# A change to a kernel

A Trainium2 kernel in raw Bass. Each change is traced through the code before it is run; then its result is given, and at the end why.

## The inputs

From the reference program:

~~~python
D_MODEL = 1024
BATCH = 1
SEQ = 512
DEPTH = 1
D_MIX = D_MODEL
D_S5 = D_MIX // 2
S5_GROUP = 16
N_S5_GROUPS = D_S5 // S5_GROUP
S5_STATE = 64
D_GDN = D_MIX - D_S5
GDN_HEAD_DIM = 128
N_GDN_HEADS = D_GDN // GDN_HEAD_DIM
CONV_WIDTH = 4
CHUNK = 64
D_IN = D_S5 + 4 * D_GDN + 2 * N_GDN_HEADS
N_EXPERT_GROUPS = 4
EXPERTS_PER_GROUP = 8
N_EXPERTS = N_EXPERT_GROUPS * EXPERTS_PER_GROUP
TOP_K_IN_GROUP = 2
D_EXPERT = D_MODEL // 4
N_MOD = 6
EPS = 1e-6
POOL_WIDTH = D_MODEL // 2
POOL_GROUPS = 4
POOL_GROUP_DIM = POOL_WIDTH // POOL_GROUPS
POOL_WINDOWS = (2, 4, 8, 16)
LRU_WIDTH = D_MODEL
LRU_HEADS = 16
LRU_HEAD_DIM = LRU_WIDTH // LRU_HEADS
RG_C = 8.0
IN_COLS = POOL_WIDTH + 2 * LRU_WIDTH + 2 * D_MODEL
N_GROUPS = 4
EXP_PER_GROUP = 4
N_EXP = N_GROUPS * EXP_PER_GROUP
TOP_K = 2
D_EXPERT_2 = D_MODEL // 2
_drawn_inputs = setup_inputs
def setup_inputs(seed=0):
    out = dict(first_inputs(seed))
    for name, value in second_inputs(seed + 1).items():
        if name != "x":
            out[name + "_2"] = value
    return out
def setup_inputs(seed=0):
    import zlib
    import numpy as np
    out = dict(_drawn_inputs(seed))
    spreads = {}
    factors = {'norm1_g': 4.548,
     'norm2_g': 3.514,
     'lam_re': 200.0,
     'lam_im': 3.611,
     'log_step': 3.437,
     's5_b_re': 6.56,
     's5_b_im': 21.31,
     's5_c_re': 4.607,
     's5_c_im': 21.588,
     'w_glu': 4.769,
     'b_glu': 55.818,
     'gdn_norm_g': 5.109,
     'norm1_g_2': 3.65,
     'pool_scale_2': 4.949,
     'conv_b_2': 2.999,
     'rg_b_r_2': 32.185,
     'rg_b_i_2': 8.0,
     'norm2_g_2': 2.743,
     'router_group_b_2': 5.149,
     'router_expert_b_2': 24.968,
     'norm_f_g_2': 22.9}
    for name, (base, spread) in spreads.items():
        noise = np.random.default_rng([zlib.crc32(name.encode()), seed]).standard_normal(out[name].shape)
        drawn = base * np.exp(spread * noise) if base else spread * noise
        out[name] = jnp.asarray(drawn.astype(out[name].dtype))
    for name, factor in factors.items():
        out[name] = (out[name] * factor).astype(out[name].dtype)
    return out
~~~

## The kernel

This version passes the check below. Parts that the changes do not touch are left out, as marked.

~~~python
from contextlib import ExitStack
import concourse.bass as bass
from concourse import mybir
F32 = mybir.dt.float32
I32 = mybir.dt.int32
U32 = mybir.dt.uint32
ALU = mybir.AluOpType
ACT = mybir.ActivationFunctionType
AX = mybir.AxisListType
P = 128
T = 512
NT = T // P
D = 1024
KD = D // P
HALF = 512
# ... lines 16 to 18 left out
CH = 64
# ... lines 20 to 25 left out
COLS = [("c", 8), ("s5_d", 4), ("b_glu", 4), ("conv_w", 48), ("gdn_g", 1), ("lam_re", 16), ("lam_im", 16),
# ... lines 27 to 38 left out
PRA0 = 29
PRB0 = 30
# ... lines 41 to 43 left out
RING = 4
# ... lines 45 to 51 left out
class Experts:
    def __init__(self, tag, NE, NG, EG, HV, F, runs, slots, early, later, router, bias, gu, dn, gate, x_rows, y_rows,
                 got, stored, got_over, stored_over, gu_ready, dn_ready, up, down, back, KEPT, homes, in_turn):
        self.tag, self.NE, self.NG, self.EG, self.HV, self.F = tag, NE, NG, EG, HV, F
        self.slots, self.early, self.later, self.router, self.bias, self.gu, self.dn, self.gate = slots, early, later, router, bias, gu, dn, gate
# ... lines 57 to 60 left out
        self.scratch = offset_of("b_re")
# ... lines 62 to 67 left out
        rows = [tiles[4 * i:4 * i + 4] for i in range(self.NP)]
        self.units = [(x, v) for row in rows for x in dict.fromkeys(row) if x < F for v in range(HV)][0:NU]
        self.steps, self.last, self.ups, self.downs = [], [], [], []
# ... lines 71 to 75 left out
        self.last = [0] * len(self.units)
        for row in rows:
            width = width_of(row)
            for v in range(HV):
                pieces = []
                for x in dict.fromkeys(row):
                    n = self.units.index((x, v))
                    self.last[n] = len(self.steps)
                    first = 32 * row.index(x)
# ... lines 85 to 117 left out
class Steps:
    def __init__(self, eng, sem):
        self.eng, self.sem, self.n = eng, sem, 0
    def mark(self, ins):
        ins.then_inc(self.sem, 1)
        self.n = self.n + 1
        return self.n
    def link(self, ins):
        self.eng.wait_ge(self.sem, self.mark(ins))
# ... lines 127 to 148 left out
class Stream:
    def __init__(self, m, src):
        self.m, self.src, self.stop = m, src, len(src)
# ... lines 152 to 167 left out
    def wait(self, pe, n):
        pe.wait_ge(self.m.w_ready[n % RING], self.loads(n))
    def free(self, ins, n):
        ins.then_inc(self.m.w_free[n % RING], 1)
    def wait_used(self, eng, n):
        eng.wait_ge(self.m.w_free[n % RING], self.frees(n))
# ... lines 174 to 177 left out
def token_mixer(nc, m, d, s5, g):
    with ExitStack() as ctx:
        sem = lambda name: ctx.enter_context(nc.semaphore(f"s5_{name}"))
        buf = m.spare.rearrange("p (n t) -> p n t", n=4)
        by_time = lambda ap: ap.rearrange("p (j n) -> p n j", j=4)
        ps = m.mix_ps
        to_row, back, states, y_ps = ps[:, 4:8, :], ps[:, 4, :], ps[:, 5:7, :], ps[:, 7, :]
        mm, copied, term, conv, sil = (sem(n) for n in ("mm", "copied", "term", "conv", "sil"))
        gm, gp, gf, gev, own = (sem(n) for n in ("gm", "gp", "gf", "gev", "own"))
        to_rows, rows, bu, rotated, x_out, y_mm, gel, to_ch, ch = \
# ... lines 188 to 193 left out
        free, state = s5.c_pow[:].rearrange("p i r c -> p (i r c)"), s5.x[:]
# ... lines 195 to 219 left out
        gates = m.gates[:].rearrange("p (t n) -> p t n", t=NT)
# ... lines 221 to 226 left out
        cmr, cx, w_ev, upd, done, zs = (sem(n) for n in ("cmr", "cx", "wev", "upd", "done", "zs"))
# ... lines 228 to 231 left out
        part = m.big[:, 2560:3584].rearrange("p (r n) -> p r n", r=2)
# ... lines 233 to 251 left out
        par, const, c_done, cb_done, fold_ready = sem("par"), sem("const"), sem("cact"), sem("cbc"), sem("fold")
# ... lines 253 to 267 left out
        with nc.Block() as block:
# ... lines 269 to 291 left out
            def _(pool):
# ... lines 293 to 326 left out
                for r in range(4):
                    rows = slice(32 * r, 32 * r + 32)
                    for j in range(4):
                        to = s5.perm[rows, j, :].rearrange("p (g j h) -> p g j h", g=2, j=4)[:, :, j, :]
# ... lines 331 to 351 left out
            def _(dve):
# ... lines 353 to 356 left out
                pairs = lambda ap: ap.rearrange("p (i n) -> p i n", i=4)
# ... lines 358 to 468 left out
                for k in (3, 2, 1):
                    end = times_power(lambda r: bin_t[:, :, r, G16 * (3 - k):G16 * (4 - k)], bb[0], bb[1], k, False)
# ... lines 471 to 519 left out
                for j in range(4):
                    o = s5.taps[:, :, G16 * j:CH]
                    end = stt(o, lags[:, :, 0:CH - G16 * j], sel[:, 0, j:j + 1], o, ALU.mult, ALU.add)
# ... lines 523 to 544 left out
                def bounded(t):
                    rows = h4(ps[:, 4 + 3 * (t % 2), :])
# ... lines 547 to 570 left out
                def update(i):
                    lv, t = steps[i]
                    dve.wait_ge(upd, i + 1)
                    b = ps[:, 4 + i % 3, :]
                    if lv < 5:
                        both = xx[:, t].rearrange("p x h n -> p (x h n)")
                        tt(both, both, b, ALU.subtract).then_inc(done, 1)
                    else:
                        tt(xx[:, t, 1], xx[:, t, 1], h4(b[:, 256:512]), ALU.subtract).then_inc(done, 1)
                        dve.wait_ge(done, i + 1)
                        c = slice(4 * t, 4 * t + 4)
                        st.link(tt(xx[:, t, 0], xx[:, t, 1], over(BETA[:, c], CH), ALU.mult))
                        tt(xx[:, t, 1], xx[:, t, 1], over(BG[:, c], CH), ALU.mult).then_inc(xs, 1)
# ... lines 584 to 597 left out
                def gate(t):
# ... lines 599 to 698 left out
            def _(act):
# ... lines 700 to 713 left out
                def silu(n):
                    act.wait_ge(conv, n + 1)
                    to, o = (channels(n), channels(n, tap_sum(n))) if n < 8 else (tap_sum(n), tap_sum(n))
# ... lines 717 to 749 left out
                own = Steps(act, act_own)
# ... lines 751 to 928 left out
            def _(pe):
# ... lines 930 to 1050 left out
                def first(i):
# ... lines 1052 to 1065 left out
                def second(i):
# ... lines 1067 to 1070 left out
                    for h in range(NH):
                        n, n2 = slice(h * CH, h * CH + CH), slice(256 + h * CH, 256 + h * CH + CH)
# ... lines 1073 to 1158 left out
                def mixed(q, lo, hi):
                    if lo == 4:
                        m.stream.wait(pe, OUT0 + q)
# ... lines 1162 to 1211 left out
                def modulation(n):
                    m.stream.wait(pe, ADA0 + n)
# ... lines 1214 to 1219 left out
                    for a4 in range(4):
                        g, cols = slice(32 * a4, 32 * a4 + 32), slice(a4 * P, (a4 + 1) * P)
# ... lines 1222 to 1224 left out
                def late_part(i):
                    h, j = i // 4, i % 4
                    m.stream.wait(pe, LATE[i])
# ... lines 1228 to 1385 left out
def load_first(sp, m, c, parts):
    for n, part in parts:
        e, v = c.units[n]
        if part != "down":
            load_up(sp, m, c, n, e * c.HV + v)
        if part != "up":
            load_down(sp, m, c, n, e * c.HV + v)
def mix_and_route(nc, m, c, chunk0, gate, scale, shift, g_src, mixer, ctx, x):
    NE, NG, EG, F, NR, NP = c.NE, c.NG, c.EG, c.F, c.NR, c.NP
    NL, NS = NG + NE, NP + EXTRA
    sem = lambda name: ctx.enter_context(nc.semaphore(f"{c.tag}r_{name}"))
    sb = lambda name, shape, dt=F32: ctx.enter_context(nc.sbuf_tensor(f"{c.tag}r_{name}", shape, dt))
    ps = x.ps
    mm, sc, ev, kept, sq, inv, root = (sem(n) for n in ("mm", "sc", "ev", "kept", "sq", "inv", "root"))
    a_ready, tr, ev_a, ev_v, flat_lg, lg_out, logit, g_in = \
        (sem(n) for n in ("a", "tr", "eva", "evv", "lt", "lo", "lg", "gin"))
    rows_in = [sem(f"rows{t}") for t in range(NT)]
    late, rk_r = sem("late"), sem("rk")
    ready, both_r, count, small, spread, rank, hot, table, own, ex_r, wide_r, order_ps = \
        (sem(n) for n in ("ready", "both", "cnt", "small", "spread", "rank", "hot", "tab", "own", "ex", "wide", "ord"))
    first_hot, half = sem("fhot"), sem("half")
    a_done, chosen, own_t = x.exps, x.chosen, sem("ownt")
    shift_ps, shift_r, shift_rows, w_r = (sem(n) for n in ("shps", "shr", "shrow", "wr"))
    tmp = m.mods[:, 0:D].rearrange("p (q n) -> p q n", q=2)
    at_par = m.par[:, c.scratch:c.scratch + D]
# ... lines 1411 to 1417 stand in the diff
    rk = sb("rk", [P, NT, NE])
    slots, both, oh = sb("slots", [P, NT, NE]), sb("both", [P, NT, NE]), sb("oh", [P, NT, 2, NE])
    gpen = sb("gpen", [P, NT, NG])
    w_lg = at(m.par, c.router).rearrange("p (k n) -> p k n", k=KD)
    cols = m.route_cols
    crow = c.bias
    if shift is not None:
# ... lines 1425 to 1434 left out
    nth, of_first = sb("nth", [P, NT]), m.t_row[:].rearrange("p (t n) -> p t n", t=NT)
# ... lines 1436 to 1444 left out
    flat = lambda ap: ap.rearrange("p a b -> p (a b)")
# ... lines 1446 to 1451 left out
    begun = 2 if gate is not None else 0
    bank_of = lambda n: 2 + n if n < begun else n % 2
    def product_of(eng, n):
        if begun <= n < 6:
            eng.wait_ge(mm, n - begun + 1)
        elif n >= 6:
            m.stream.wait_used(eng, chunk0 + n % 2)
    def sync(sp):
# ... lines 1460 to 1466 stand in the diff
                m.stream.wait_used(sp, chunk0)
                m.stream.wait_used(sp, chunk0 + 1)
                load_first(sp, m, c, c.later)
            else:
                sp.wait_ge(a_ready, 2 * t + 2)
                sp.dma_start(c.x_rows[t * P:(t + 1) * P, :], a[t]).then_inc(rows_in[t], 16)
# ... lines 1473 to 1478 stand in the diff
                                    (steps4[:], [[P, 4]], 0, 0)):
            pool.iota(ap, pat, base=base, channel_multiplier=chan, allow_small_or_imprecise_dtypes=True).then_inc(ready, 1)
        for e in range(NE):
            pool.memset(where[:, 0, e:e + 1], float(c.base[e])).then_inc(ready, 1)
            pool.memset(where[:, 1, e:e + 1], float(c.cap[e])).then_inc(ready, 1)
        pool.wait_ge(chosen, 1)
        for t in range(NT):
            pool.wait_ge(rows_in[t], 16)
        gather(pool, m, c, 1)
    def tensor(pe):
        def product(n, k0=0, k1=KD):
            t, q = n // 2, n % 2
            if t == 0 and k0 == 0:
                m.stream.wait(pe, chunk0 + q)
            if n >= begun + 2 and k0 == 0:
# ... lines 1494 to 1501 stand in the diff
                return
            if t == NT - 1:
                m.stream.free(last, chunk0 + q)
            else:
                last.then_inc(mm, 1)
# ... lines 1507 to 1515 left out
        def logits(t):
# ... lines 1517 to 1520 left out
            for k in range(KD):
                if k % 4 == 0:
                    pe.wait_ge((ev_a, ev_v)[k // 4], t + 1)
                last = pe.matmul(ps[0:NL, 4, 0:P], w_lg[:, k, :], m.y_t[:, k, t * P:(t + 1) * P], start=(k == 0),
# ... lines 1525 to 1536 left out
        def keep_clock(bank, *widths):
            for n in widths:
                pe.matmul(ps[:, bank, 0:n], m.ident[:], m.x[:, 0, 0:n], start=True, stop=True)
# ... lines 1540 to 1558 left out
        if shift is not None:
            for k in range(KD):
                last = pe.matmul(ps[0:NL, 4, 256:257], w_lg[:, k, :], cols[:, 1, k:k + 1], start=(k == 0), stop=(k == KD - 1))
            last.then_inc(shift_ps, 1)
        product(2)
        if shift is not None:
# ... lines 1565 to 1579 left out
        keep_clock(1, HALF)
# ... lines 1581 to 1593 left out
        pe.matmul(flat(base_at), m.ones[0:NE, :], flat(wide[:, 0:2, :]), start=True, stop=True).then_inc(spread, 1)
# ... lines 1595 to 1598 left out
    def table_products(pe):
        pe.wait_ge(wide_r, 3)
        pe.matmul(flat(ends_at), m.ones[0:NE, :], flat(wide[:, 3:5, :]), start=True, stop=True)
        pe.wait_ge(hot, 2)
        for i in range(2 * NT):
            last = pe.matmul(pt, roh[:, i, :], joh[:, i, :], start=(i == 0), stop=(i == 2 * NT - 1))
        last.then_inc(table, 1)
    def scalar(act):
# ... lines 1607 to 1612 stand in the diff
            act.wait_ge(ev, 2 * t + 2)
            act.activation(a[t], m.x[:, t, :], ACT.Square, accum_out=m.ss[:, t:t + 1]).then_inc(sq, 1)
            if t < NT - 1:
                root_of(t)
            act.wait_ge(tr, 2 * t + 1)
            act.activation(m.y_t[:, 0:4, t * P:(t + 1) * P], ps[:, 2, :].rearrange("p (k n) -> p k n", k=4), ACT.Copy)\
               .then_inc(ev_a, 1)
            if t == NT - 1:
                root_of(t)
            act.wait_ge(flat_lg, t + 1)
            if t:
                act.wait_ge(logit, t)
            act.activation(flat_t[:], ps[0:NL, 4, 0:P], ACT.Copy).then_inc(lg_out, 1)
        act.wait_ge(a_ready, 2 * NT)
        act.dma_start(c.x_rows[(NT - 1) * P:, :], a[NT - 1]).then_inc(rows_in[NT - 1], 16)
        act.wait_ge(rank, NT)
        act.wait_ge(first_hot, NT)
        act.activation(rk[:], pr, ACT.Copy).then_inc(rk_r, 1)
        act.wait_ge(rows_in[2], 16)
        for h in range(2):
            act.wait_ge((half, x.tr)[h], 1)
            act.activation(x.xt[:, 4 * h:4 * h + 4, :], ps[:, h, :].rearrange("p (k n) -> p k n", k=4), ACT.Copy)\
               .then_inc((x.xa, x.xd)[h], 1)
        act.wait_ge(late, NT)
        act.activation(gex[:], gex[:], ACT.Exp).then_inc(a_done, 1)
        act.activation(E2, DV, ACT.Exp).then_inc(a_done, 1)
    def vector(dve):
        st = Steps(dve, own)
        tt, ts, stt, red = dve.tensor_tensor, dve.tensor_scalar, dve.scalar_tensor_tensor, dve.tensor_reduce
        def add_product(n):
            t, q = n // 2, n % 2
            product_of(dve, n)
            x = m.x[:, t, q * HALF:(q + 1) * HALF]
            y = ps[:, bank_of(n), :]
            if gate is not None:
# ... lines 1648 to 1650 left out
                tt(y, ps[:, bank_of(n), :], gate[:, q * HALF:(q + 1) * HALF], ALU.mult).then_inc(sc, 1)
# ... lines 1652 to 1668 left out
        def turned(t):
            dve.wait_ge(tr, 2 * t + 2)
            dve.tensor_copy(m.y_t[:, 4:8, t * P:(t + 1) * P], ps[:, 3, :].rearrange("p (k n) -> p k n", k=4)).then_inc(ev_v, 1)
# ... lines 1672 to 1699 left out
        def late_of(t):
            of = lambda ap: ap[:, t:t + 1]
            st.link(ts(gex[:, t, :], lg[:, t, 0:NG], of(GMAX), None, ALU.subtract))
            tt(of(DV), of(V2), of(V1), ALU.subtract).then_inc(late, 1)
# ... lines 1704 to 1706 left out
        if shift is None:
            as_columns(dve, st, cols[:, 0, :], a[0], scale, m.ident)
            tt(w_lg, w_lg, over(cols[:, 0, :], NL), ALU.mult).then_inc(w_r, 1)
# ... lines 1710 to 1712 left out
        if shift is not None:
            dve.wait_ge(shift_ps, 1)
            dve.tensor_copy(shift_col[:], ps[0:NL, 4, 256:257]).then_inc(shift_r, 1)
            tt(w_lg, w_lg, over(cols[:, 0, :], NL), ALU.mult).then_inc(w_r, 1)
# ... lines 1717 to 1771 left out
        for b in range(2):
# ... lines 1773 to 1775 left out
            tt(joh[:, s, :], joh[:, s, :], over(flat(ids[:, two, :]), NS), ALU.mult).then_inc(hot, 1)
# ... lines 1777 to 1781 left out
        st = Steps(dve, own_t)
# ... lines 1783 to 1793 left out
def gather(pool, m, c, i):
    to = m.y_t[:].rearrange("p k n -> p (k n)").rearrange("p (b n) -> p b n", b=4)[:, i % 2, :]
    pool.indirect_dma_start(to, None, c.x_rows, bass.IndirectOffsetOnAxis(c.token[:, i:i + 1], 0), bounds_check=T - 1,
                            oob_is_err=False).then_inc(c.got[i % 2], 16)
def experts(nc, m, c, tail_of, ctx, x):
    HV, NP, NJ = c.HV, c.NP, len(c.steps)
    sem = lambda name: ctx.enter_context(nc.semaphore(f"{c.tag}x_{name}"))
    sb = lambda name, shape, dt=F32: ctx.enter_context(nc.sbuf_tensor(f"{c.tag}x_{name}", shape, dt))
    free = m.y_t[:].rearrange("p k n -> p (k n)").rearrange("p (b n) -> p b n", b=4)
# ... lines 1803 to 1805 left out
    hs, h, ht, ps, tr, xa, xd = x.hs, x.h, x.ht, x.ps, x.tr, x.xa, x.xd
    ovf, in_x = sb("ovf", [1, 1 + EXTRA]), sb("in_x", [1, 2, c.NE])
    sl, hr, htr, hte, ya, yd, own, listed, complete = \
        (sem(n) for n in ("sl", "hr", "htr", "hte", "ya", "yd", "own", "lst", "complete"))
    x.out_at, x.listed, x.complete = out_at, listed, complete
    x.hr, x.htr, x.hte, x.ya, x.yd = hr, htr, hte, ya, yd
# ... lines 1812 to 1817 left out
    def up_done(eng, j):
        eng.wait_ge(c.up, c.ups[j])
    def down_done(eng, j):
        eng.wait_ge(c.down, c.downs[j])
# ... lines 1822 to 1851 left out
    def gpsimd(pool):
        def scatter(i):
            pool.wait_ge(ya, i + 1)
            pool.wait_ge(yd, i + 1)
            pool.indirect_dma_start(c.y_rows, bass.IndirectOffsetOnAxis(c.dest[:, i:i + 1], 0),
                                    out_at(i), None, bounds_check=2 * T - 1, oob_is_err=False)\
                .then_inc(c.stored[i % 2], 16)
        for i in range(NP):
            if i + 2 < NP:
                pool.wait_ge(tr, i + 1)
                gather(pool, m, c, i + 2)
            if 2 <= i < NP - L + 2:
                scatter(i - 2)
        rest.gpsimd(pool)
        tail.gpsimd(pool)
# ... lines 1867 to 1934 left out
    def scalar(act):
        def x_in(i):
            act.wait_ge(tr, i + 1)
            act.activation(xt[:, 0:4, :], ps[:, 0, :].rearrange("p (k n) -> p k n", k=4), ACT.Copy).then_inc(xa, 1)
        def silu(j):
            up_done(act, j)
            if j:
                act.wait_ge(hr, j)
            act.activation(hs[:], ps[:, 2 + j % 2, 0:256], ACT.Silu).then_inc(sl, 1)
        def h_t(j):
            act.wait_ge(htr, j + 1)
            act.activation(ht[:].rearrange("p k n -> p (k n)"), ps[:, 4, 0:256], ACT.Copy).then_inc(hte, 1)
        def y_out(j):
            i = j // HV
            down_done(act, j)
            if 2 <= i < NP - L + 2:
                act.wait_ge(c.stored[i % 2], 16 * (i // 2))
            act.activation(out_at(i)[:, 0:HALF], ps[:, 6, :], ACT.Copy).then_inc(ya, 1)
        for j in range(NJ):
            silu(j)
            if j == 0:
                h_t(0)
            if j % HV == HV - 1 and j + 1 < NJ:
                x_in(j // HV + 1)
            if j and j % HV == 0 and c.gate is None:
                y_out(j - 1)
            if j:
                h_t(j)
            if j % 3 == 1 and 1 <= j // 3 <= L:
                act.wait_ge(pick_ps, j // 3)
                act.activation(x.pick[:, j // 3 - 1, :], ps[:, 5, :], ACT.Copy).then_inc(x.pick_in, 1)
        if c.gate is None:
            y_out(NJ - 1)
            act.activation(out_at(NP - 1)[:, HALF:D], ps[:, 7, :], ACT.Copy).then_inc(yd, 1)
        rest.scalar(act)
        tail.scalar(act)
    def vector(dve):
        st = Steps(dve, own)
        tt, ts, stt, red = dve.tensor_tensor, dve.tensor_scalar, dve.scalar_tensor_tensor, dve.tensor_reduce
# ... lines 1974 to 1991 left out
        def picks(l):
            slot, first = x.weight[:, 2], float((NP - L) * P)
# ... lines 1994 to 2042 left out
def overflow(nc, m, c, x, ctx):
    sem = lambda name: ctx.enter_context(nc.semaphore(f"{c.tag}o_{name}"))
    sb = lambda name, shape, dt=F32: ctx.enter_context(nc.sbuf_tensor(f"{c.tag}o_{name}", shape, dt))
    HV, NP, NJ = c.HV, c.NP, len(c.steps)
    wg = m.units[:, 3, 0:SLOT].rearrange("p (k n) -> p k n", k=KD)
    wd = m.units[:, 3, SLOT:UNIT].rearrange("p (k n) -> p k n", k=2)
    xg, ysb, xt, hs, h, ht, ps = m.units[:, 2, 0:D], m.units[:, 2, D:2 * D], x.xt, x.hs, x.h, x.ht, x.ps
    idx, to, dest = sb("idx", [P, 1], U32), sb("to", [P, 1], U32), sb("dest", [P, 2], U32)
# ... lines 2051 to 2053 left out
        (sem(n) for n in ("clean", "wr", "wr2", "idx", "tr", "xe", "up", "sl", "hr", "htr", "hte", "dn", "ye"))
    all_stored = c.scattered
    again = m.units[:, 3, 0:2 * 2 * D].rearrange("p (b k n) -> p b k n", b=2, k=2)
    again_in, again_done, own = [sem("agin0"), sem("agin1")], sem("agdone"), sem("own")
    def tiles(eng, body, before, behind=None):
# ... lines 2059 to 2066 left out
    def sync(sp):
        def before():
            sp.wait_ge(c.down, c.downs[NJ - 1])
        def body(i):
# ... lines 2071 to 2073 left out
            used = [sp.snap(i * HV + v) for v in range(HV)]
# ... lines 2075 to 2083 left out
        def behind():
            rows = c.y_rows.rearrange("(k t p) n -> t p k n", k=2, t=NT)
# ... lines 2086 to 2091 left out
    def gpsimd(pool):
        def before():
            all_stored(pool)
            pool.wait_ge(c.up, c.ups[NJ - 1])
            pool.wait_ge(c.down, c.downs[NJ - 1])
            pool.memset(xg, 0.0).then_inc(clean, 1)
            pool.memset(dest[:], 0).then_inc(clean, 1)
            pool.wait_ge(clean, 2)
        def body(i):
            pool.tensor_copy(idx[:], c.token[:, bass.ds(i + NP, 1)]).then_inc(idx_r, 1)
            pool.tensor_copy(dest[:, 0:1], c.dest[:, bass.ds(i + NP, 1)]).then_inc(idx_r, 1)
            pool.drain()
            pool.indirect_dma_start(xg, None, c.x_rows, bass.IndirectOffsetOnAxis(idx[:], 0),
                                    bounds_check=T - 1, oob_is_err=False).then_inc(got, 16)
            pool.wait_ge(got, i * 16 + 16)
            pool.wait_ge(ye, i * 2 + 2)
            pool.tensor_tensor(to[:], dest[:, 0:1], dest[:, 1:2], ALU.add)
            pool.drain()
            pool.indirect_dma_start(c.y_rows, bass.IndirectOffsetOnAxis(to[:], 0), ysb, None,
                                    bounds_check=2 * T - 1, oob_is_err=False).then_inc(stored, 16)
            pool.wait_ge(stored, i * 16 + 16)
        tiles(pool, body, before)
        pool.memset(to[:], 0).then_inc(x.complete, 1)
# ... lines 2115 to 2146 left out
    def scalar(act):
        def before():
            act.wait_ge(c.up, c.ups[NJ - 1])
            act.wait_ge(c.down, c.downs[NJ - 1])
            act.wait_ge(x.hr, NJ)
            all_stored(act)
        def body(i):
            act.wait_ge(tr, i + 1)
            for q in range(2):
                act.activation(xt[:, 4 * q:4 * q + 4, :], ps[:, q, :].rearrange("p (k n) -> p k n", k=4), ACT.Copy)\
                   .then_inc(xe, 1)
            for v in range(HV):
                act.wait_ge(up, i * HV + v + 1)
                act.activation(hs[:], ps[:, 2, 0:256], ACT.Silu).then_inc(sl, 1)
                act.wait_ge(htr, i * HV + v + 1)
                act.activation(ht[:].rearrange("p k n -> p (k n)"), ps[:, 4, 0:256], ACT.Copy).then_inc(hte, 1)
            if c.gate is None:
                act.wait_ge(down, i * HV + HV)
                for q in range(2):
                    act.activation(ysb[:, q * HALF:(q + 1) * HALF], ps[:, 6 + q, :], ACT.Copy).then_inc(ye, 1)
            act.wait_ge(stored, i * 16 + 16)
        tiles(act, body, before)
    def vector(dve):
# ... lines 2170 to 2172 left out
        def body(i):
# ... lines 2174 to 2176 left out
            if c.gate is not None:
                dve.wait_ge(down, i * HV + HV)
                for q in range(2):
                    cols = slice(q * HALF, (q + 1) * HALF)
# ... lines 2181 to 2194 left out
def load_rows(sp, c, y):
    rows = c.y_rows.rearrange("(k t p) n -> t p k n", k=2, t=NT)
# ... lines 2197 to 2204 left out
def last_rows(pe, c, x, sem):
    first = c.NP - c.KEPT
    def add(t, q, l):
        half = slice(q * HALF, (q + 1) * HALF)
        return pe.matmul(x.ps[:, 2 * t + q, :], x.pick[:, l, t * P:(t + 1) * P], x.out_at(first + l)[:, half],
                         start=(l == 0), stop=(l == c.KEPT - 1))
# ... lines 2211 to 2233 left out
def combine_and_store(nc, m, c, x, ctx, d):
    sem = lambda name: ctx.enter_context(nc.semaphore(f"{c.tag}c_{name}"))
# ... lines 2236 to 2240 left out
    g_in, done, own, sq, inv, root, scaled, fin_a, fin_v, stored, most, last = \
        (sem(n) for n in ("g", "done", "own", "sq", "inv", "root", "z", "fina", "finv", "stored", "most", "last"))
# ... lines 2243 to 2255 left out
    def gpsimd(pool):
        return
    def tensor(pe):
        last_rows(pe, c, x, last)
    def scalar(act):
        for t in range(NT):
            for q in range(2):
                act.wait_ge(done, 2 * t + q + 1)
                if t:
                    act.wait_ge(sq, 2 * t - 1 + q)
                act.activation(junk[:, halves[q]], m.x[:, t, halves[q]], ACT.Square, accum_out=ss[:, t, q:q + 1]).then_inc(sq, 1)
            act.wait_ge(inv, t + 1)
            act.activation(ms[:, t:t + 1], ms[:, t:t + 1], ACT.Sqrt).then_inc(root, 1)
            act.wait_ge(scaled, 2 * t + 1)
            act.wait_ge(root, t + 1)
            act.activation(y[t][:, 1, halves[0]], y[t][:, 0, halves[0]], ACT.Copy, scale=ms[:, t:t + 1]).then_inc(fin_a, 1)
    chain = Steps(None, own)
    def between(dve, j, place):
        chain.eng = dve
# ... lines 2275 to 2278 left out
        st = chain
        stt, ts, tt = dve.scalar_tensor_tensor, dve.tensor_scalar, dve.tensor_tensor
# ... lines 2281 to 2311 left out
    s.lru, s.gate, s.pool, s.pool_y = tiles(0, 8), tiles(4096, 8), tiles(8192, 4), tiles(10240, 4)
    s.heads = m.big[:, 12288:13312].rearrange("p (a b c) -> p a b c", a=2, b=8)
    s.pool_w = m.big[:, 13312:13824].rearrange("p (a b) -> p a b", a=4)
    s.merge_gate = [s.gate[:, q, :] for q in range(8)] + [m.mods[:, q * T:(q + 1) * T] for q in range(6)]
    s.merge_gate += [m.big[:, 12288 + q * T:12288 + (q + 1) * T] for q in range(2)]
    return s
def combine_and_project(nc, m, c, x, ctx, d, s):
    N = NIN2 * 4
    sem = lambda name: ctx.enter_context(nc.semaphore(f"p2_{name}"))
    sb = lambda name, shape: ctx.enter_context(nc.sbuf_tensor(f"p2_{name}", shape, F32))
    pz, ps = x.ps[:, 0:4, :], x.ps[:, 4:8, :]
# ... lines 2323 to 2330 left out
    g_in, added, scaled, sq_x, sq_z, inv, root, a_ready, tr, ev, fin = \
        (sem(n) for n in ("g", "add", "z", "sqx", "sqz", "inv", "root", "a", "tr", "ev", "fin"))
    part = lambda n: m.mods[:, n * T:(n + 1) * T]
# ... lines 2334 to 2336 left out
    mm, ev_a, ev_v = sem("mm"), sem("eva"), sem("evv")
    own, pown, zeroed, dense_r, conv, gmm, ra, aa, sq, mu_r, mu_q, pin, pmm, pev, ca, cv, cnt_r, xdone = \
        (sem(n) for n in ("own", "pown", "zero", "dense", "conv", "gmm", "ra", "aa", "sq", "mur", "muq", "pin", "pmm",
                          "pev", "ca", "cv", "cnt", "xd"))
    taps = at(m.par, "conv_w2")
    lam = at(m.par, "lam2")
    def product_of(eng, n):
        if n % 4 == 3:
            m.stream.wait_used(eng, IN20 + n // 4)
        else:
            eng.wait_ge(mm, n // 4 * 3 + n % 4 + 1)
    def copied_out(eng, n):
        if n < 16:
            eng.wait_ge(ev_a if n % 2 else ev_v, n // 2 + 1)
        elif n < 20:
            eng.wait_ge(ev_v, n - 7)
        else:
            eng.wait_ge(ev_a, n - 11)
# ... lines 2355 to 2358 left out
    def sync(sp):
# ... lines 2360 to 2363 left out
        sp.dma_start(m.big[:, 12288:13312], d["heads"]).then_inc(m.heads_in, 16)
        sp.dma_start(m.big[:, 13312:13824], d["pool_w"]).then_inc(m.heads_in, 16)
# ... lines 2366 to 2372 left out
    def tensor(pe):
# ... lines 2374 to 2396 left out
        pe.wait_ge(added, 2)
# ... lines 2398 to 2400 left out
        m.stream.wait(pe, IN20)
# ... lines 2402 to 2410 left out
        for n in range(N):
            if n % 4 == 0:
                m.stream.wait(pe, IN20 + n // 4)
# ... lines 2414 to 2418 left out
            else:
                last.then_inc(mm, 1)
# ... lines 2421 to 2431 left out
    def scalar(act):
        st = Steps(act, sq)
        def squares_x(t):
            act.wait_ge(added, 2 * t + 2)
# ... lines 2436 to 2445 left out
        def turned(t):
            act.wait_ge(tr, t + 1)
            for h in range(2):
                act.activation(m.a_t[:, 4 * h:4 * h + 4, t * P:(t + 1) * P], x.ps[:, 2 * t + h, :].rearrange("p (k n) -> p k n", k=4),
                               ACT.Copy).then_inc(ev, 1)
        def first_norm(t):
            act.wait_ge(root, t // 2 + 1)
            act.activation(m.x[:, t, :], y[t][:, 0, :], ACT.Copy, scale=ms[:, t // 2, t % 2:t % 2 + 1]).then_inc(fin, 1)
        def coefficients(n):
# ... lines 2455 to 2458 left out
            act.activation(i_[:], ps[:, b + 1, :], ACT.Sigmoid, bias=at(m.par, "b_i")[:, n:n + 1]).then_inc(ra, 1)
# ... lines 2460 to 2489 left out
        for n in range(8):
            product_of(act, 2 * n + 1)
            act.activation(s.gate[:, n, :], pz[:, (2 * n + 1) % 4, :], ACT.Gelu_apprx_tanh).then_inc(ev_a, 1)
# ... lines 2493 to 2497 left out
        for n in range(20, N):
            product_of(act, n)
            act.activation(s.merge_gate[n - 20], pz[:, n % 4, :], ACT.Sigmoid).then_inc(ev_a, 1)
# ... lines 2501 to 2505 left out
    def gpsimd(pool):
        st = Steps(pool, pown)
        pool.wait_ge(x.pick_in, c.KEPT)
        pool.memset(dense, 0.0).then_inc(zeroed, 1)
        pool.wait_ge(c.up, c.ups[-1])
        pool.wait_ge(c.down, c.downs[-1])
        st.link(pool.iota(cnt[:, 3, :], [[1, T]], base=0, channel_multiplier=0, allow_small_or_imprecise_dtypes=True))
        for g in range(4):
            pool.tensor_scalar(cnt[:, g, :], cnt[:, 3, :], 1.0, float(2 << g), ALU.add, ALU.min).then_inc(cnt_r, 1)
        for g in range(4):
            copied_out(pool, 16 + g)
            pool.wait_ge(ca, g + 1)
            st.link(pool.tensor_copy(w2[:], s.pool[:, g, :]))
            src, dst = w2, w3
            for k in range(g + 1):
                h = 1 << k
                st.link(pool.tensor_copy(dst[:, 0:h], src[:, 0:h]))
                st.link(pool.tensor_tensor(dst[:, h:], src[:, h:], src[:, :T - h], ALU.add))
                src, dst = dst, src
            st.link(pool.tensor_tensor(src[:], src[:], cnt[:, g, :], ALU.mult))
            pool.tensor_tensor(s.pool[:, g, :], src[:], s.pool[:, g, :], ALU.subtract).then_inc(pin, 1)
            pool.wait_ge(pin, g + 1)
    def between(dve, j, place):
        return
    def vector(dve):
        st = Steps(dve, own)
        tt, ts, stt = dve.tensor_tensor, dve.tensor_scalar, dve.scalar_tensor_tensor
        def scale(t):
            if t == 0:
                dve.wait_ge(g_in, 32)
            dve.wait_ge(added, 2 * t + 2)
# ... lines 2537 to 2551 left out
        def lru_tail(n):
# ... lines 2553 to 2561 left out
            tt(s.lru[:, n, :], s.lru[:, n, :], s.gate[:, n, :], ALU.mult).then_inc(xdone, 1)
# ... lines 2563 to 2572 left out
        add_last(dve, m, x, 2, last_in, most, added)
        scale(2)
        add_rows(dve, st, m, c, x, y, 3, most)
        add_last(dve, m, x, 3, last_in, most, added)
# ... lines 2577 to 2588 left out
        for n in range(8):
            b = n % 2
            copy_out(2 * n, s.lru[:, n, :])
# ... lines 2592 to 2598 left out
            o, q = xc[:, b, :], s.lru[:, n, :]
            w = lambda k: taps[:, 4 * n + k:4 * n + k + 1]
            copied_out(dve, 2 * n)
            st.link(ts(o, q, w(3), at(m.par, "conv_b2")[:, n:n + 1], ALU.mult, ALU.add))
            st.link(stt(o[:, 1:], q[:, :T - 1], w(2), o[:, 1:], ALU.mult, ALU.add))
            st.link(stt(o[:, 2:], q[:, :T - 2], w(1), o[:, 2:], ALU.mult, ALU.add))
            stt(o[:, 3:], q[:, :T - 3], w(0), o[:, 3:], ALU.mult, ALU.add).then_inc(conv, 1)
# ... lines 2606 to 2612 left out
        lru_tail(7)
        copy_out(18, s.pool[:, 2, :])
        copy_out(19, s.pool[:, 3, :])
    o = Shared()
    o.between = between
# ... lines 2618 to 2661 stand in the diff
def expert_semaphores(sem):
    return dict(gu_ready=[sem(f"x_gu{n}") for n in range(NU)], dn_ready=[sem(f"x_dn{n}") for n in range(NU)],
                up=sem("x_up"), down=sem("x_down"),
                back=[sem(f"x_back{n}") for n in range(NT + 1)])
def clear_semaphores(nc, sems):
    with nc.Block() as block:
        @block.gpsimd
        def _(pool):
            pool.sem_clear(sems)
def moe(nc, m, c, chunk0, gate, scale, shift, g_src, mixer, tail_of):
    with ExitStack() as ctx:
        keep = lambda name, shape, dt=F32: ctx.enter_context(nc.sbuf_tensor(f"{c.tag}_{name}", shape, dt))
        sem = lambda name: ctx.enter_context(nc.semaphore(f"{c.tag}_{name}"))
# ... lines 2675 to 2681 left out
        x.ps = m.mix_ps if gate is not None else ctx.enter_context(nc.psum_tensor(f"{c.tag}_ps", [P, 8, HALF], F32))
        x.tr, x.xa, x.xd, x.chosen, x.order_r, x.exps = (sem(n) for n in ("tr", "xa", "xd", "tok", "ord", "ad"))
        x.xt = m.par[:, c.scratch:c.scratch + D].rearrange("p (k n) -> p k n", k=KD)
        route = mix_and_route(nc, m, c, chunk0, gate, scale, shift, g_src, mixer, ctx, x)
        work = experts(nc, m, c, tail_of, ctx, x)
        with nc.Block() as block:
            @block.sync
# ... lines 2689 to 2691 left out
            @block.gpsimd
# ... lines 2693 to 2695 left out
            @block.tensor
# ... lines 2697 to 2699 left out
            @block.scalar
# ... lines 2701 to 2703 left out
            @block.vector
# ... lines 2705 to 2709 left out
def program(nc, d):
    with ExitStack() as ctx:
        sb = lambda name, shape, dt=F32: ctx.enter_context(nc.sbuf_tensor(name, shape, dt))
        sem = lambda name: ctx.enter_context(nc.semaphore(name))
        m = Shared()
        d["x_rows"] = nc.dram_tensor("x_rows", (T, D), F32, kind="Internal").ap()
        d["x_rows2"] = nc.dram_tensor("x_rows2", (T, D), F32, kind="Internal").ap()
        d["y_rows"] = nc.dram_tensor("y_rows", (2 * T, D), F32, kind="Internal").ap()
# ... lines 2718 to 2720 left out
        m.mods = sb("mods", [P, 6 * D])
        m.store = sb("store", [P, STORE])
        m.ring = m.store[:, 0:RING * SLOT].rearrange("p (s n) -> p s n", s=RING)
        m.units = m.store[:].rearrange("p (s n) -> p s n", s=NU - 1)
        m.big = m.store[:, RING * SLOT:STORE]
        m.par = sb("par", [P, NCOL])
        m.rows = sb("rows", [P, NROW])
# ... lines 2728 to 2731 left out
        m.gate2 = masks[:]
        m.t_row = sb("t_row", [P, T])
        m.route_cols = sb("route_cols", [P, 2, KD])
        m.w_ready = [sem(f"w_ready{n}") for n in range(RING)]
        m.w_free = [sem(f"w_free{n}") for n in range(RING)]
# ... lines 2737 to 2740 left out
        with nc.semaphore("first_of_phases") as first:
            m.phase_sems = range(first.num, LAST_SEM)
# ... lines 2743 to 2750 left out
        m.stream = Stream(m, src)
# ... lines 2752 to 2762 left out
        m1 = Experts(tag="m1", homes=(1, 4), in_turn=False, KEPT=2, NE=32, NG=4, EG=8, HV=1, F=5, runs=runs1, slots=(0, 3, 4, 2, 1, 5), early=first_three + [(3, "down"), (4, "down")],
                     later=[(3, "up"), (4, "up")], router="w_router", bias=None,
                     gu=d["gu"], dn=d["dn"], gate=m.gate2, x_rows=d["x_rows"], y_rows=d["y_rows"], **gathers[0], **sems)
# ... lines 2766 to 2772 left out
        m.y_t = m.a_t = sb("y_t", [P, KD, T])
# ... lines 2774 to 2802 left out
def _layouts(i):
# ... lines 2804 to 2816 left out
    cols = dict(
# ... lines 2818 to 2830 left out
    return dict(
        x=f(i["x"][0].reshape(NT, P, D).transpose(1, 0, 2)),
        cols=f(np.concatenate([cols[n].reshape(P, k) for n, k in COLS], 1)),
        rows=f(np.concatenate([i["a_log"][0], i["dt_bias"][0], i["router_group_b_2"][0], i["router_expert_b_2"][0]])),
# ... lines 2835 to 2855 left out
~~~

## The check

Each version is built for the chip and then run in the instruction-level simulator with its race detector on. The run must end, and the outputs must be finite and agree with the reference within bounds. A version can fail by a data race, a semaphore race, a deadlock, NaN or inf, wrong values, a read of memory that it has not written, or a refusal by the build. The simulator fills memory that was never written with NaN and refuses most reads of bytes that still belong to an earlier tile.

## Change 1, to the kernel above

~~~diff
--- before.py
+++ after.py
@@ -1411,7 +1411,7 @@
     a = [sb("a0", [P, D])[:], sb("a1", [P, D])[:], at_par, m.mods[:, D:2 * D]]
     if g_src is not None:
         scale = m.mods[:, 4 * D:5 * D]
-        merge = Merge(m, mixer, sem, ps)
+        merge = Merge(m, c, mixer, sem, ps, a[0], a[1])
     ms = sb("ms", [P, NT])
     flat_t = sb("lt", [NL, P])
     lg, el, cand = sb("lgs", [P, NT, NL]), sb("el", [P, NE]), sb("cand", [P, NT, 2, NE])
@@ -1460,7 +1460,7 @@
         if g_src is not None:
             sp.dma_start(scale, g_src.partition_broadcast(P)).then_inc(g_in, 16)
             m.stream.load(sp, OUT20 + 1, NCHUNK)
-            sp.wait_ge(merge.done, KD)
+            merge.rows_done(sp, NT - 1, KD - 1)
         load_first(sp, m, c, c.early)
         for t in range(NT):
             if t == NT - 1:
@@ -1473,6 +1473,8 @@
         for t in range(NT):
             sp.wait_ge(rows_in[t], 16)
     def gpsimd(pool):
+        if mixer is not None:
+            merge.gpsimd(pool)
         for ap, pat, base, chan in ((iot[:], [[1, 32]], 0, 0), (iot_m[:], [[1, 32]], -64, 0),
                                     (row_of[:].rearrange("p (q a b) -> p q a b", q=4, a=8), [[32, 4], [1, 8], [8, 4]], 0, 0),
                                     (ids[:], [[P, NT], [T, 2]], -8192, 1), (e_col[:], [[0, 1]], 0, 1),
@@ -1494,8 +1496,8 @@
                 pe.wait_ge(ev, n - 1)
             w = m.ring[:, (chunk0 + q) % RING, :].rearrange("p (k n) -> p k n", k=KD)
             for k in range(k0, k1):
-                if n == 0 and mixer is not None:
-                    pe.wait_ge(merge.done, k + 1)
+                if mixer is not None and q == 0 and t % 2 == 0:
+                    merge.rows_done(pe, t, k)
                 last = pe.matmul(ps[:, n % 2, :], m.y_t[:, k, t * P:(t + 1) * P], w[:, k, :], start=(k == 0),
                                  stop=(k == KD - 1))
             if k1 < KD:
@@ -1607,6 +1609,8 @@
         def root_of(t):
             act.wait_ge(inv, t + 1)
             act.activation(ms[:, t:t + 1], ms[:, t:t + 1], ACT.Sqrt).then_inc(root, 1)
+        if mixer is not None:
+            merge.scalar(act)
         if gate is not None:
             act.activation(m.gate2, m.mods[:, 5 * D:6 * D], ACT.Copy).then_inc(kept, 1)
         for t in range(NT):
@@ -2618,44 +2622,187 @@
     o.early, o.sync, o.gpsimd, o.tensor, o.scalar, o.vector = early, sync, gpsimd, tensor, scalar, vector
     return o
 class Merge:
-    def __init__(self, m, s, sem, ps):
+    def __init__(self, m, c, s, sem, ps, a0, a1):
         self.m, self.s, self.ps = m, s, ps
-        self.mm, self.used, self.done = sem("mgmm"), sem("mgused"), sem("mgdone")
+        self.mm, self.added, self.moved, self.weights, self.tokens, self.done, self.own = \
+            (sem(f"mg{n}") for n in ("mm", "add", "out", "sum", "tsum", "done", "own"))
+        self.events = [("a", 0, n) for n in ("p1", "p2")] + [("b", 0, n) for n in ("p1", "p2")]
+        self.events += [(w, 0, n) for w in "ab" for n in ("p5", "p6", "p3", "p7", "p4") if (w, n) != ("b", "p4")]
+        self.events += [(w, 1, n) for w in "ab" for n in ("p1", "p2", "p5", "p6", "p3", "p7")]
+        self.adds = [("a", 0, "c11"), ("b", 0, "c11")]
+        self.adds += [(w, 0, n) for w in "ab" for n in ("u2", "u4", "c12", "u3", "c22", "c21")]
+        self.adds += [(w, 1, n) for w in "ab" for n in ("c11", "u2", "u4", "c12", "u3", "c22", "c21")]
+        self.moves = [("a", 0), ("b", 0), ("a", 1), ("b", 1)]
+        flat = lambda ap, k: ap.rearrange("p (k n) -> p k n", k=k)
+        part = lambda n: m.mods[:, n * T:(n + 1) * T]
+        par_at = m.par[:, c.scratch:c.scratch + D]
+        pool = s.pool_y.rearrange("p k (h t) -> p k h t", h=2)
+        lru = s.lru.rearrange("p k (h t) -> p k h t", h=2)
+        cols = lambda ap, k: {(a, b): ap[:, a * k:(a + 1) * k, 1 - b, :] for a in range(2) for b in range(2)}
+        self.right = {"a": cols(pool, 2), "b": cols(lru, 4)}
+        self.right_sums = {"a": {1: flat(m.t_row[:], 2), 2: flat(part(6), 2), 3: self.right["a"][0, 1], 4: flat(part(7), 2)},
+                           "b": {1: flat(a0, 4), 2: flat(a1, 4), 3: self.right["b"][0, 1], 4: flat(m.gate2, 4)}}
+        self.left_sums = {"a": [flat(m.y_t[:, n, :], 2) for n in (4, 5, 6)],
+                          "b": [flat(ap, 4) for ap in (par_at, m.big[:, 13312:14336], m.mods[:, 5 * D:6 * D])]}
+        pairs = lambda ap: ap.rearrange("p (b t) -> p b t", b=2)
+        gates = [s.gate[:, 2 * n:2 * n + 2, :] for n in range(4)] + [pairs(m.mods[:, n * D:(n + 1) * D]) for n in range(3)]
+        gates += [pairs(m.big[:, 12288:13312])]
+        self.gates = {"a": gates[0:4], "b": gates[4:8]}
+        ya = m.big[:, 8192:10240].rearrange("p (k t) -> p k t", k=4)
+        self.sums = {("a", u): [ya[:, 0:2, :], ya[:, 2:4, :]] for u in range(2)}
+        self.sums.update({("b", u): [m.y_t[:, 4 * u:4 * u + 2, :], m.y_t[:, 4 * u + 2:4 * u + 4, :]] for u in range(2)})
+        self.n1, self.n2 = slice(HALF // 2, HALF), slice(0, HALF // 2)
+    def chunk(self, w, u):
+        return PRA0 if w == "a" else PRB0 + u
+    def block(self, w, u, a, b):
+        ap = self.m.ring[:, self.chunk(w, u) % RING, :]
+        n, k = (D, 2) if w == "a" else (HALF, 4)
+        first = (HALF * u if w == "a" else 0) + 2 * P * a
+        return ap.rearrange("p (k n) -> p k n", n=n)[:, k * b:k * b + k, first:first + 2 * P]
+    def bank(self, w, n):
+        return self.ps[:, (4 if w == "a" else 0) + n, :]
+    def multiplied(self, eng, w, u, what):
+        if (w, u, what) in self.events:
+            eng.wait_ge(self.mm, self.events.index((w, u, what)) + 1)
+        else:
+            self.m.stream.wait_used(eng, self.chunk(w, u))
+    def added_up(self, eng, w, u, what):
+        eng.wait_ge(self.added, self.adds.index((w, u, what)) + 1)
+    def moved_out(self, eng, w, u):
+        eng.wait_ge(self.moved, self.moves.index((w, u)) + 1)
+    def weights_added(self, eng, w, u, n):
+        eng.wait_ge(self.weights, 4 * self.moves.index((w, u)) + n)
+    def tokens_added(self, eng, w, n):
+        eng.wait_ge(self.tokens, 4 * "ab".index(w) + n)
+    def rows_done(self, eng, t, k):
+        eng.wait_ge(self.done, 3 * (k // 4) + 1 + (k % 4) // 2 * (1 + t // 2))
+    def part(self, pe, w, u, bank, left, right):
+        for p in range(2):
+            for k in range(right.shape[1]):
+                last = pe.matmul(self.bank(w, bank)[:, p * HALF // 2:(p + 1) * HALF // 2], left[:, k, p * P:(p + 1) * P], right[:, k, :],
+                                 start=(k == 0), stop=(k == right.shape[1] - 1))
+        return last
+    def plain(self, pe, w, u):
+        b = self.right[w]
+        if u == 0 or w == "b":
+            self.m.stream.wait(pe, self.chunk(w, u))
+        if u:
+            self.added_up(pe, w, 0, "c12")
+        self.part(pe, w, u, 0, self.block(w, u, 0, 0), b[0, 0]).then_inc(self.mm, 1)
+        if u:
+            self.added_up(pe, w, 0, "u3")
+        self.part(pe, w, u, 1, self.block(w, u, 0, 1), b[1, 0]).then_inc(self.mm, 1)
+    def summed(self, pe, w, u):
+        b, t, (s1, s2, s4) = self.right[w], self.right_sums[w], self.left_sums[w]
+        if u:
+            self.added_up(pe, w, 0, "c22")
+        self.weights_added(pe, w, u, 1)
+        self.tokens_added(pe, w, 1)
+        self.part(pe, w, u, 2, s1, t[1]).then_inc(self.mm, 1)
+        if u:
+            self.added_up(pe, w, 0, "c21")
+        self.weights_added(pe, w, u, 2)
+        self.tokens_added(pe, w, 2)
+        self.part(pe, w, u, 3, s2, t[2]).then_inc(self.mm, 1)
+        self.moved_out(pe, w, u)
+        self.weights_added(pe, w, u, 3)
+        self.part(pe, w, u, 0, s4, b[1, 1]).then_inc(self.mm, 1)
+        self.added_up(pe, w, u, "c11")
+        self.weights_added(pe, w, u, 4)
+        self.tokens_added(pe, w, 4)
+        self.part(pe, w, u, 1, self.block(w, u, 1, 0), t[3]).then_inc(self.mm, 1)
+        self.added_up(pe, w, u, "u2")
+        last = self.part(pe, w, u, 3, self.block(w, u, 1, 1), t[4])
+        if (w, u) == ("a", 0):
+            last.then_inc(self.mm, 1)
+        else:
+            self.m.stream.free(last, self.chunk(w, u))
     def tensor(self, pe):
-        m, s, ps = self.m, self.s, self.ps
-        m.stream.wait(pe, PRA0)
-        wa = m.ring[:, PRA0 % RING, :].rearrange("p (k n) -> p k n", k=4)
-        for n in range(8):
-            c, j = PRB0 + n // 4, n % 4
-            if j == 0:
-                m.stream.wait(pe, c)
-            if n >= 2:
-                pe.wait_ge(self.used, 2 * (n - 1))
-            wb = m.ring[:, c % RING, :].rearrange("p (k n) -> p k n", k=KD)
-            b = 4 + 2 * (n % 2)
-            for k in range(4):
-                last = pe.matmul(ps[:, b, :], wa[:, k, n * P:(n + 1) * P], s.pool_y[:, k, :], start=(k == 0), stop=(k == 3))
-            if n == 7:
-                m.stream.free(last, PRA0)
-            for k in range(KD):
-                last = pe.matmul(ps[:, b + 1, :], wb[:, k, j * P:(j + 1) * P], s.lru[:, k, :], start=(k == 0), stop=(k == KD - 1))
-            if j == 3:
-                m.stream.free(last, c)
-            else:
-                last.then_inc(self.mm, 1)
+        self.plain(pe, "a", 0)
+        self.plain(pe, "b", 0)
+        self.summed(pe, "a", 0)
+        self.summed(pe, "b", 0)
+        for w in "ab":
+            self.plain(pe, w, 1)
+            self.summed(pe, w, 1)
+    def scalar(self, act):
+        for w, u in self.moves:
+            self.multiplied(act, w, u, "p1")
+            act.activation(self.sums[w, u][0][:, :, self.n2], self.bank(w, 0).rearrange("p (b t) -> p b t", b=2), ACT.Copy).then_inc(self.moved, 1)
+    def gpsimd(self, pool):
+        for w, u in self.moves:
+            s1, s2, s4 = self.left_sums[w]
+            w11, w12, w21, w22 = (self.block(w, u, a, b) for a in range(2) for b in range(2))
+            if u == 0 or w == "b":
+                self.m.stream.wait(pool, self.chunk(w, u))
+            if u:
+                self.multiplied(pool, w, 0, "p5")
+            pool.tensor_tensor(s1, w21, w22, ALU.add).then_inc(self.weights, 1)
+            if u:
+                self.multiplied(pool, w, 0, "p6")
+            self.weights_added(pool, w, u, 1)
+            pool.tensor_tensor(s2, s1, w11, ALU.subtract).then_inc(self.weights, 1)
+            if u:
+                self.multiplied(pool, w, 0, "p3")
+            self.weights_added(pool, w, u, 2)
+            pool.tensor_tensor(s4, w12, s2, ALU.subtract).then_inc(self.weights, 1)
+            pool.tensor_tensor(w21, w11, w21, ALU.subtract).then_inc(self.weights, 1)
+    def token_sums(self, dve):
+        tt = dve.tensor_tensor
+        for w in "ab":
+            b, t = self.right[w], self.right_sums[w]
+            tt(t[1], b[0, 1], b[0, 0], ALU.subtract).then_inc(self.tokens, 1)
+            self.tokens_added(dve, w, 1)
+            tt(t[2], b[1, 1], t[1], ALU.subtract).then_inc(self.tokens, 1)
+            tt(t[3], b[1, 1], t[3], ALU.subtract).then_inc(self.tokens, 1)
+            self.tokens_added(dve, w, 2)
+            tt(t[4], b[1, 0], t[2], ALU.subtract).then_inc(self.tokens, 1)
     def vector(self, dve):
-        m, s, ps = self.m, self.s, self.ps
-        for n in range(8):
-            if n % 4 == 3:
-                m.stream.wait_used(dve, PRB0 + n // 4)
-            else:
-                dve.wait_ge(self.mm, n // 4 * 3 + n % 4 + 1)
-            b = 4 + 2 * (n % 2)
-            a0, b0 = s.merge_gate[n], s.merge_gate[8 + n]
-            dve.tensor_tensor(a0, a0, ps[:, b, :], ALU.mult).then_inc(self.used, 1)
-            dve.tensor_tensor(b0, b0, ps[:, b + 1, :], ALU.mult).then_inc(self.used, 1)
-            dve.wait_ge(self.used, 2 * n + 2)
-            dve.tensor_tensor(m.y_t[:, n, :], a0, b0, ALU.add).then_inc(self.done, 1)
+        st = Steps(dve, self.own)
+        tt = dve.tensor_tensor
+        n1, n2 = self.n1, self.n2
+        from_bank = lambda w, n: self.bank(w, n).rearrange("p (b t) -> p b t", b=2)
+        def add(w, u, what, to, have, bank):
+            tt(to, have, from_bank(w, bank), ALU.add).then_inc(self.added, 1)
+        def begin(w, u):
+            top, low = self.sums[w, u]
+            self.moved_out(dve, w, u)
+            self.multiplied(dve, w, u, "p2")
+            add(w, u, "c11", top[:, :, n1], top[:, :, n2], 1)
+        def gated(w, u, r, n):
+            rows = self.sums[w, u][r][:, :, n]
+            st.link(tt(rows, rows, self.gates[w][2 * u + r][:, :, n], ALU.mult))
+            if w == "b":
+                tt(rows, rows, self.sums["a", u][r][:, :, n], ALU.add).then_inc(self.done, 1)
+        def end(w, u):
+            top, low = self.sums[w, u]
+            self.multiplied(dve, w, u, "p6")
+            add(w, u, "u2", low[:, :, n1], top[:, :, n2], 3)
+            self.multiplied(dve, w, u, "p5")
+            self.added_up(dve, w, u, "u2")
+            add(w, u, "u4", top[:, :, n2], low[:, :, n1], 2)
+            self.multiplied(dve, w, u, "p3")
+            self.added_up(dve, w, u, "u4")
+            add(w, u, "c12", top[:, :, n2], top[:, :, n2], 0)
+            self.multiplied(dve, w, u, "p7")
+            add(w, u, "u3", low[:, :, n1], low[:, :, n1], 1)
+            self.added_up(dve, w, u, "u3")
+            add(w, u, "c22", low[:, :, n2], low[:, :, n1], 2)
+            gated(w, u, 0, slice(0, HALF))
+            self.added_up(dve, w, u, "c22")
+            gated(w, u, 1, n2)
+            self.multiplied(dve, w, u, "p4")
+            add(w, u, "c21", low[:, :, n1], low[:, :, n1], 3)
+            self.added_up(dve, w, u, "c21")
+            gated(w, u, 1, n1)
+        self.token_sums(dve)
+        begin("a", 0)
+        begin("b", 0)
+        end("a", 0)
+        end("b", 0)
+        for w in "ab":
+            begin(w, 1)
+            end(w, 1)
 def gather_semaphores(sem, tag):
     return dict(got=[sem(f"{tag}_got{n}") for n in range(2)], stored=[sem(f"{tag}_stored{n}") for n in range(2)],
                 got_over=sem(f"{tag}_got_over"), stored_over=sem(f"{tag}_stored_over"))
~~~

### Trace

1. The diff, in order.
- `Merge(m, c, mixer, sem, ps, a[0], a[1])`: the merge gets two row buffers and `c.scratch`.
- SP: `merge.done >= KD` becomes `rows_done(sp, NT - 1, KD - 1)`, ahead of the early expert loads.
- Pool runs `merge.gpsimd` first.
- `product`: waits on `merge.rows_done(pe, t, k)` for q = 0 and even t; the write stays in PSUM bank `n % 2`.
- ACT runs `merge.scalar` first.
- `Merge`: eight pairs of direct products become two 2x2 block schemes ("a", "b") for each of two output halves u. PSUM banks 4-7 serve "a", 0-3 serve "b". New semaphores are added, moved, weights, tokens, own. Scratch is in `y_t`, `mods`, `par`, `big`, `t_row`, `gate2`, a0, a1.

2. Is the algebra right? Pool forms s1 = w21+w22, s2 = s1-w11, s4 = w12-s2, and w21 becomes w11-w21. DVE forms t1 = B12-B11, t2 = B22-t1, t3 = B22-B12 and t4 = B21-t2. Then c11 = p1+p2, u2 = p1+p6, u4 = u2+p5, c12 = u4+p3, u3 = u2+p7, c22 = u3+p5 and c21 = u3+p4, where t4 has the opposite sign of the usual form, so the addition is right. In `cols`, index b picks token half 1-b, so b = 0 is tokens 256:512, which is `n1`. Result placement agrees. Values are right if the order holds.

3. Do the mm counts agree? PE issues a0 p1,p2; b0 p1,p2; a0 p5,p6,p3,p7,p4; b0 p5,p6,p3,p7; then six for a1 and six for b1. `events` lists exactly these. The p4 of b0, a1 and b1 goes to `stream.free` of chunks 30, 29 and 31. One free per chunk matches the old code. Closed.

4. Does `rows_done` name the right count? Only "b" increments `done`: b0 gives row pair 0 (1), pair 1 low tokens (2), pair 1 high tokens (3), and b1 gives 4, 5, 6. For t = 0, k = 0, 2, 4, 6 wait for 1, 2, 4, 5. For t = 2, k = 2 waits for 3 and k = 6 for 6. SP waits for 3+1+2 = 6. All are right for the contents of `y_t`.

5. Operands. Pool touches only SBUF (ring, `y_t`, `par`, `big`, `mods`), so the Trainium skill's PSUM page rule against GpSimd there is kept. DVE adds take one PSUM input each. Each product part is 256 fp32 columns, and both parts fit one 2 KiB bank. Overflow's units imply SLOT 4096 and UNIT 6144 (`wd` is two blocks of D columns), so with five units `big` has 30720-16384 = 14336 columns, and `13312:14336` ends exactly there.

6. In-place writes: could the Pool write of w21 meet a reader? Pool waits for weights 2 first, so s1 is complete, and p7 waits for weights 4. DVE's t3 overwrites B12 after tokens 1, and PE's p1 and p2 read only B11 and B21. For u = 1, Pool waits for p5, p6 and p3 of u = 0 before it refills s1, s2, s4. These close.

7. Banks inside the merge. p3 rewrites bank 0 of its set after `moved_out`; p7 rewrites bank 1 after c11; p4 rewrites bank 3 after u2. With u = 1, p1 waits for c12, p2 for u3, p5 for c22 and p6 for c21 of u = 0. Each previous reader is covered.

8. Are the `sums` buffers reused safely? `self.sums = {("a", u): [ya[:, 0:2, :], ya[:, 2:4, :]] for u in range(2)}` gives a0 and a1 the same columns of `big`. The last reader of a0's sums is `gated("b", 0, r, n)` on DVE: `tt(rows, rows, self.sums["a", u][r]...)`. The first writer for a1 is ACT: `self.multiplied(act, w, u, "p1")`, then an activation into `self.sums["a", 1][0][:, :, self.n2]`. ACT waits only for mm, event 14 (4+5+4 events precede it).

9. What does PE know when it raises mm to 14? `adds` is a c11, b c11 (1, 2), a's u2..c21 (3-8), b's u2, u4, c12, u3, c22, c21 (9-14). PE's strongest wait before a1 p1 is `added_up(pe, "b", 0, "u2")`, 9, for b0's p4. `plain("a", 1)` waits for a0 c12, 5. After count 9 DVE still has u4, c12, u3, c22, the gate multiply, and only then the read of ya[0:2] in `gated("b", 0, 0, ...)`. Neither `done` nor added 14 is waited for by PE or ACT there. ACT's earlier moves add nothing later. So the ACT write to ya[:, 0:2, 0:256] and the DVE read of the same bytes have no ordering path: an SBUF race that an early write would turn into wrong sums.

10. A similar question at the hand-over to the output product. "b" owns banks 0-3, and `product(0)` writes bank 0. Its k = 0 wait is done >= 1, met already by b0. PE's last merge wait is added for (b, 1, "u2"). DVE's `add("b", 1, "c12", ..., 0)` reads p3 from bank 0 after u2 and u4. The product's first wait that covers this read is k = 4, done >= 4, after k = 0..3 have written the bank. `stream.wait` of chunk 32 concerns slot 0, not chunk 31. The caller lines around 1540-1558 are left out, and any wait there is not shown; on the printed lines this is a second unordered pair, a TensorE write against a DVE read of one bank. The skill's PSUM page calls that a collision, with no arbitration by the hardware. Bank 1 is safe: `product(1)` follows done >= 5.

11. Deadlock check. The chain PE p1 -> ACT move -> DVE c11 -> PE p7 and Pool sums -> PE p5 has no backward wait, and slot 1 for chunk 33 frees at a1's p4, which needs nothing from chunk 33. No cycle appears.

12. Weighing: algebra, counts, operands and progress hold. Two orderings do not. The shared `ya` columns lie wholly in printed lines and are met first; bank 0 follows. Timing might keep the values right, but the ordering is missing on every schedule, so the race detector is expected to refuse the version for a data race.

Verdict before the run: it fails with a data race (chance of passing: 6 in 100).

### Result

The version failed with a data race.

~~~text
RaceCondition: Single-core race (core 0)
WRITE(store) without proper synchronization with prior op READ(store) which is DVE instruction #932, but this WRITE is only synchronized with DVE instructions through #926.
Prior Instruction I-11383 : DVE TensorTensor wait:S[m2r_mgown]>=4 out=[dt.float32@y_t_set:[[4096, 128], [1, 1024]]] in=[dt.float32@y_t_set:[[4096, 128], [1, 1024]], dt.float32@store_set+24576:[[30720, 128], [1, 1024]]] op=AluOpType.add  update:S[m2r_mgdone]++1
Current Instruction I-11016 : ACT Activation wait:S[m2r_mgmm]>=14 out=[dt.float32@store_set+24576:[[30720, 128], [512, 2], [1, 256]]] in=[dt.float32@m2_ps_set+2048:[[4096, 128], [1, 512]], 0, 1, 0] func=ActivationFunctionType.Copy  update:S[m2r_mgout]++1
~~~

## Trying a fix

Steps 8 and 9 found this: ACT's I-11016, waiting only for `m2r_mgmm` 14, overwrites store+24576, which DVE's I-11383 reads before raising `m2r_mgdone` to 1. ACT needs that count. Step 10's bank 0 slip is mended too, with a PE wait covering banks 0 and 1.

~~~diff
--- before.py
+++ after.py
@@ -2726,7 +2726,10 @@
             self.plain(pe, w, 1)
             self.summed(pe, w, 1)
+        self.added_up(pe, "b", 1, "u3")
     def scalar(self, act):
         for w, u in self.moves:
             self.multiplied(act, w, u, "p1")
+            if (w, u) == ("a", 1):
+                self.rows_done(act, 0, 0)
             act.activation(self.sums[w, u][0][:, :, self.n2], self.bank(w, 0).rearrange("p (b t) -> p b t", b=2), ACT.Copy).then_inc(self.moved, 1)
     def gpsimd(self, pool):
~~~

`rows_done(act, 0, 0)` waits for done 1, after the last read of the two `ya` blocks that ACT rewrites. The closing PE wait, added 26, follows the last DVE reads of banks 0 and 1. Both counts need only products already issued, so no cycle arises. A fault in left-out lines, such as another use of the new scratch, could still show; a pass is likely. Chance of passing: 80 in 100.

The patched version failed with a data race.

~~~text
RaceCondition: Single-core race (core 0)
WRITE(store) without proper synchronization with prior op READ(store) which is DVE instruction #937, but this WRITE is only synchronized with DVE instructions through #936.
Prior Instruction I-11395 : DVE TensorTensor wait:S[m2r_mgown]>=6 out=[dt.float32@y_t_set+1280:[[4096, 128], [512, 2], [1, 256]]] in=[dt.float32@y_t_set+1280:[[4096, 128], [512, 2], [1, 256]], dt.float32@store_set+25856:[[30720, 128], [512, 2], [1, 256]]] op=AluOpType.add  update:S[m2r_mgdone]++1
Current Instruction I-11400 : DVE TensorTensor wait:S[m2r_mgmm]>=17 out=[dt.float32@store_set+25856:[[30720, 128], [512, 2], [1, 256]]] in=[dt.float32@store_set+24576:[[30720, 128], [512, 2], [1, 256]], dt.float32@m2_ps_set+3584:[[4096, 128], [1, 512]]] op=AluOpType.add  update:S[m2r_mgadd]++1
~~~

### A second try, on top of the first

The first fault is gone: DVE is now past the a1 move, and a race that it hid shows, within DVE itself. I-11395 is the second operation of `gated("b", 0, 1, n1)`: it reads store+25856, the n1 half of a0's second sum, and raises `m2r_mgdone` to 3. I-11400 is u2 of a1, which writes those bytes through the shared `ya[:, 2:4, :]`. Its mm wait of 17 (13 events, then p1, p2, p5, p6) says nothing of that read; DVE is synchronized only through #936, the link before #937. Program order is not accepted as completion. The change's shared `sums` columns set it off. DVE must see done 3 before u2; the wait in `end` keeps the sharing and all other overlap.

~~~diff
--- before.py
+++ after.py
@@ -2781,4 +2781,6 @@
             top, low = self.sums[w, u]
             self.multiplied(dve, w, u, "p6")
+            if (w, u) == ("a", 1):
+                self.rows_done(dve, 2, 2)
             add(w, u, "u2", low[:, :, n1], top[:, :, n2], 3)
             self.multiplied(dve, w, u, "p5")
~~~

`rows_done(dve, 2, 2)` is done 3, raised by the very read in question, earlier on the same queue, so it cannot deadlock. Later DVE rewrites follow waits on added or own counts that cover their readers: u4 after u2, u3 after u4, c21 after c22, and b1 uses `y_t` rows that DVE has not touched before in the merge. The remaining risk is scratch reuse in left-out routing lines, now reached for the first time. Chance of passing: 82 in 100.

The patched version passed the check.

The pass confirms that done 1 before ACT's copy and done 3 before u2 cure the reported races; the patched version was not run on a chip. The bank 0 wait was never tested alone, and its need rests partly on left-out lines around the call. It is stricter than bank 0 needs: that is free at added 25, c12, but the patch waits for 26, u3.

## Why change 1 failed

The rule, from the code and the first message: a buffer may be rewritten only after its last reader, and a wait on the matmul count carries only PE's products up to the last one that it counts and what PE had waited for. The second rule comes from the second run: the check did not accept DVE's rewrite on queue order alone, so DVE too needs a wait that reaches its own earlier read. Most rewrites in `end` have one, because they first wait for the sum before them. The u2 of a1 did not: its own wait is for matmul count 17, and the last DVE step that any wait had reached, #936, is the one just before the old reader at the end of b0's sums.

The old merge had no shared sums: each n had its own gate tiles, and within the merge only DVE wrote them. On the ACT side a chip is exposed too, since the skill's architecture page says that engines run in parallel and order only through semaphores. An early ACT copy would put new products into the old rows. On the DVE side the runs show only the check's report: the reader comes first on DVE's own queue, with c11 of a1 between it and u2, so the wait of the second try may do no more than quiet the check.

The trace in hindsight. The verdict was right: steps 8 and 9 decided it, and their counts, event 14 with 13 before it and added 9, recount correctly.

Step 8 looked only for a reader and a writer on different engines. It missed that DVE itself rewrites the second shared block, which the first patch left open and the second run showed. Step 12's "Two orderings do not" is therefore short by one.

Step 10's pair, b1's c12 read of bank 0 against product 0's write, is in neither message, so no run shows it as a failure. It rests partly on left-out lines around the call; on the printed lines it is likely real, and the patched version orders it.

To carry over. When a restructured product reuses one scratch buffer for its next half, find the last reader of each part, on any engine, and check that the next writer's semaphore counts past it. A wait on the matmul count proves only PE's products up to the last one that it counts and what PE itself had waited for, and the check did not take DVE's own queue order as proof either.
